# A change to a kernel

A Trainium2 kernel in Tile. Each change is traced through the code before it is run; then its result is given, and at the end why.

## The inputs

From the reference program:

~~~python
D_MODEL = 1024
BATCH = 1
SEQ = 1024
DEPTH = 1
POOL_WINDOWS = (2, 4, 8, 16)
POOL_WIDTH = D_MODEL // 2
POOL_GROUP = POOL_WIDTH // len(POOL_WINDOWS)
N_HEADS = 8
QK_NOPE = 64
QK_ROPE = 32
QK_HEAD = QK_NOPE + QK_ROPE
V_HEAD = 64
ATTN_WIDTH = N_HEADS * V_HEAD
Q_LORA = D_MODEL // 4
KV_LORA = D_MODEL // 8
MIX_WIDTH = POOL_WIDTH + ATTN_WIDTH
IN_SPLITS = (POOL_WIDTH, POOL_WIDTH, Q_LORA, KV_LORA, QK_ROPE, ATTN_WIDTH)
IN_WIDTH = sum(IN_SPLITS)
ROPE_THETA = 10000.0
Q_BLOCK = 128
EPS = 1e-6
kernel_name = "hybrid_pool_mla_adaln_encoder_layer"
_drawn_inputs = setup_inputs
def setup_inputs(seed: int = 0) -> dict:
    key = jax.random.key(seed)
    ks = jax.random.split(key, 20)
    L, D = DEPTH, D_MODEL
    nrm = lambda k, shape, fan: jax.random.normal(k, shape, jnp.float32) * fan ** -0.5
    gain = lambda k, shape: 1.0 + 0.05 * jax.random.normal(k, shape, jnp.float32)
    return {
        "x": jax.random.normal(ks[0], (BATCH, SEQ, D), jnp.float32),
        "c": jax.random.normal(ks[1], (BATCH, D), jnp.float32),
        "positions": jnp.tile(jnp.arange(SEQ, dtype=jnp.int32)[None, :], (BATCH, 1)),
        "ada_w": nrm(ks[2], (L, D, 3 * D), D) * 0.5,
        "ada_b": 0.02 * jax.random.normal(ks[3], (L, 3 * D), jnp.float32),
        "norm_g": gain(ks[4], (L, D)),
        "w_in": nrm(ks[5], (L, D, IN_WIDTH), D),
        "pool_w": nrm(ks[6], (L, len(POOL_WINDOWS), POOL_GROUP, POOL_GROUP), POOL_GROUP),
        "pool_scale": gain(ks[7], (L, POOL_WIDTH)),
        "g_q_lat": gain(ks[8], (L, Q_LORA)),
        "w_uq": nrm(ks[9], (L, Q_LORA, N_HEADS * QK_HEAD), Q_LORA),
        "g_kv_lat": gain(ks[10], (L, KV_LORA)),
        "w_ukv": nrm(ks[11], (L, KV_LORA, N_HEADS * (QK_NOPE + V_HEAD)), KV_LORA),
        "g_qnorm": gain(ks[12], (L, QK_HEAD)),
        "g_knorm": gain(ks[13], (L, QK_HEAD)),
        "w_out": nrm(ks[14], (L, MIX_WIDTH, D), MIX_WIDTH),
    }
def setup_inputs(seed=0):
    import zlib
    import numpy as np
    out = dict(_drawn_inputs(seed))
    spreads = {}
    factors = {'ada_b': 5.407,
     'norm_g': 5.913,
     'pool_scale': 8.0,
     'g_q_lat': 8.0,
     'w_uq': 4.902,
     'g_kv_lat': 8.0,
     'g_qnorm': 8.0,
     'g_knorm': 8.0}
    for name, (base, spread) in spreads.items():
        noise = np.random.default_rng([zlib.crc32(name.encode()), seed]).standard_normal(out[name].shape)
        drawn = base * np.exp(spread * noise) if base else spread * noise
        out[name] = __import__('jax').numpy.asarray(drawn.astype(out[name].dtype))
    for name, factor in factors.items():
        out[name] = (out[name] * factor).astype(out[name].dtype)
    return out
~~~

## The kernel

This version passes the check below. Parts that the changes do not touch are left out, as marked.

~~~python
from contextlib import ExitStack
import concourse.bass as bass
import concourse.tile as tile
from concourse import mybir
from concourse._compat import with_exitstack
from concourse.masks import make_identity
F32 = mybir.dt.float32
F32R = mybir.dt.float32r
F16 = mybir.dt.float16
I32 = mybir.dt.int32
AF = mybir.ActivationFunctionType
ALU = mybir.AluOpType
AX = mybir.AxisListType
PSUM = bass.MemoryType.PSUM
P = 128
S = 1024
D = 1024
NK = 8
H = 8
LAT = 416
HD = 96
HW = 97
VW = 130
EPS = 1e-6
WINDOWS = (2, 4, 8, 16)
MAGIC = 12582912.0
TWO_PI_PARTS = (6.28125, 0.001934051513671875, 1.255422830581665e-06, 2.430839973754928e-10)
INV_2PI = 0.15915494309189535
GC = 384
XH = 5
XS = (0, 1)
YX = (1, 2)
SMK = 0
SQ = 512
TBK = 4
YS = (7, 8, 9)
GTG = ("xl5", "xh6", "xl6", "xh7")
Y67 = (("xh0", "xl0"), ("xh2", "xl2"))
RT = ("xh4", "xl4", "xh5", "xh3")
LN2 = 0.6931471805599453
SM_AB, SM_NG, SM_GL, SM_PS, SM_INV, SM_EDGE, SM_N = 0, 24, 32, 35, 39, 55, 119
@with_exitstack
def body(ctx, tc, small, cond, xT, ada_sc, ada_sh, ada_gt, w_lat, w_fm, pool_w, w_uq, w_ukv, gains, pos, w_out, out):
    nc = tc.nc
    V, A, G, T, SY = nc.vector, nc.scalar, nc.gpsimd, nc.tensor, nc.sync
    def f32(ap):
        return ap.bitcast(F32)
    cp = ctx.enter_context(tc.tile_pool(name="const", bufs=1))
    wp = ctx.enter_context(tc.tile_pool(name="wring", bufs=2))
    xp = ctx.enter_context(tc.tile_pool(name="xsplit", bufs=1))
    def const(shape, name, dt=F32):
        return cp.tile(shape, dt, tag=name, name=name)
    sm = const([P, SM_N], "small")
    adab_s = sm[:, SM_AB:SM_AB + 24]
    ng_s = sm[:, SM_NG:SM_NG + 8]
# ... lines 56 to 58 left out
    edge_s = sm[:, SM_EDGE:SM_EDGE + 64]
    ident = const([P, P], "ident")
    make_identity(nc, ident)
    identr = const([P, P], "identr", F32R)
    V.tensor_copy(identr, ident)
    ones = const([P, P], "ones")
    V.memset(ones, 1.0)
    ebias = const([P, 1], "ebias")
    V.memset(ebias, 6.0 * LN2)
    ab1 = const([P, NK], "ab1")
    a_col = const([P, NK], "a_col")
    shift = const([P, NK], "shift")
    gate = const([P, NK], "gate")
    rstd = const([P, NK], "rstd")
    rb = const([P, S], "rb")
    bias_fm = const([P, 12], "bias_fm")
    vsc = const([P, 1], "vsc")
    ksc = const([P, 1], "ksc")
    esc = const([P, 1], "esc")
    xh = [xp.tile([P, S], F32R, tag=f"xh{k}", name=f"xh{k}") for k in range(NK)]
    xl = [xp.tile([P, S], F32R, tag=f"xl{k}", name=f"xl{k}") for k in range(NK)]
    def mod_col(dst, w, cb):
        V.scalar_tensor_tensor(w, w, 1.0, cb, ALU.mult, ALU.mult, accum_out=dst)
    def rsqrt0(y, v):
        V.tensor_scalar(y.bitcast(I32), v.bitcast(I32), 1, None, ALU.logical_shift_right)
        V.tensor_scalar(y.bitcast(I32), y.bitcast(I32), -1.0, 1597463007.0, ALU.mult, ALU.add)
    def rsqrt_(tmp, dst, ssq, n, d):
        v, t = tmp[:, 0, :n], tmp[:, 1, :n]
        V.tensor_scalar(v, ssq, 1.0 / d, EPS, ALU.mult, ALU.add)
        rsqrt0(dst, v)
        for _ in range(3):
            V.tensor_tensor(t, dst, dst, ALU.mult)
            V.scalar_tensor_tensor(t, t, -0.5, v, ALU.mult, ALU.mult)
            V.scalar_tensor_tensor(dst, t, 1.5, dst, ALU.add, ALU.mult)
    pre = ctx.enter_context(ExitStack())
    bank = pre.enter_context(tc.tile_pool(name="psB", bufs=7, space=PSUM))
    smallp = pre.enter_context(tc.tile_pool(name="psC", bufs=1, space=PSUM))
    def bk(name):
        return bank.tile([P, 512], F32, tag="b", name=name)
    def sbk(name):
        return smallp.tile([P, 512], F32, tag="sm", name=name)
    fm_ps = {}
    def fm_weights(i):
        raw = wp.tile([P, NK, P], F32, tag="raw", name=f"fraw{i}")
        SY.dma_start(raw, w_fm[i])
        hi = wp.tile([P, NK, P], F32R, tag="whi", name=f"whi{i}")
        lo = wp.tile([P, NK, P], F32R, tag="wlo", name=f"wlo{i}")
        for k in range(NK):
            ak = a_col[:, k:k + 1]
            A.activation(hi[:, k, :], raw[:, k, :], AF.Copy, scale=ak)
            V.scalar_tensor_tensor(lo[:, k, :], raw[:, k, :], ak, f32(hi[:, k, :]), ALU.mult, ALU.subtract)
        return raw, hi, lo
    def fm_bias(i, pb):
        G.tensor_tensor(pb, pb, shift.unsqueeze(2).broadcast_to([P, NK, P]), ALU.mult)
        for n in (4, 2, 1):
            G.tensor_tensor(pb[:, :n], pb[:, :n], pb[:, n:2 * n], ALU.add)
        psb = sbk(f"psb{i}")
        T.matmul(psb[:, 0:1], pb[:, 0, :], ones[:, 0:1], start=True, stop=True)
        V.tensor_copy(bias_fm[:, i:i + 1], psb[:, 0:1])
    def fm_mm(i, hi, lo, k0=0, k1=NK):
        if k0 == 0:
            fm_ps[i] = [bk(f"fps{i}_{n}") for n in range(2)]
        ps = fm_ps[i]
        for k in range(k0, k1):
            for j, (w, x_) in enumerate(((hi, xh), (hi, xl), (lo, xh))):
                for n in range(2):
                    T.matmul(ps[n], w[:, k, :], x_[k][:, n * 512:(n + 1) * 512],
                             start=(k == 0 and j == 0), stop=(k == NK - 1 and j == 2))
        return ps
    fm_w = {}
    def fm_tile(i):
        if i not in fm_w:
            fm_w[i] = fm_weights(i)
        raw, hi, lo = fm_w.pop(i)
        if i + 1 < 12:
            fm_w[i + 1] = fm_weights(i + 1)
        ps = fm_mm(i, hi, lo)
        fm_bias(i, raw)
        return ps
    tab = ctx.enter_context(ExitStack())
    tb = tab.enter_context(tc.tile_pool(name="tab", bufs=1, side="right"))
    TA = tb.tile([P, NK, 32], F32, tag="TA", name="TA")
    TB = tb.tile([P, NK, 32], F32, tag="TB", name="TB")
    krr = tb.tile([P, NK, 32], F32, tag="krr", name="krr")
    rqk = tb.tile([P, 2, NK, H], F32, tag="rqk", name="rqk")
    up = ctx.enter_context(ExitStack())
    mp = up.enter_context(tc.tile_pool(name="mid", bufs=1, side="right"))
    lat = mp.tile([P, NK, LAT], F32, tag="lat", name="lat")
    rlat = mp.tile([P, 2, NK], F32, tag="rlat", name="rlat")
    gn = rb[:, 704:896].rearrange("p (i c) -> p i c", i=2)
    ggk = mp.tile([P, 64], F32, tag="ggk", name="ggk")
    gqr, gkr = gn[:, 0, 64:], gn[:, 1, 64:]
    KA = krr
    KB = mp.tile([P, NK, 32], F32, tag="KB", name="KB")
    pos_i = mp.tile([P, NK], I32, tag="pos_i", name="pos_i")
    posf = mp.tile([P, NK], F32, tag="posf", name="posf")
    wu_tags = ("wuqh", "wuql", "wkvh", "wkvl")
    with ExitStack() as pa:
        ap = pa.enter_context(tc.tile_pool(name="pA", bufs=1))
        cb = ap.tile([P, D], F32, tag="cb", name="cb")
# ... lines 159 to 161 left out
        wlh = [ap.tile([P, LAT], F32R, tag=f"wlh{k}", name=f"wlh{k}") for k in range(NK)]
        wll = [ap.tile([P, LAT], F32R, tag=f"wll{k}", name=f"wll{k}") for k in range(NK)]
        wlr = [ap.tile([P, LAT], F32, tag=f"wlr{k}", name=f"wlr{k}") for k in range(NK)]
        sumsq = ap.tile([P, S], F32, tag="sumsq", name="sumsq")
        a_raw = ap.tile([P, NK], F32, tag="a_raw", name="a_raw")
        sh_raw = ap.tile([P, NK], F32, tag="sh_raw", name="sh_raw")
        NT1 = 7
        lps = [bk(f"lps{t}") for t in range(NT1)]
        def lat_mm(ps, t, k, passes=(0, 1, 2)):
            ts_ = slice(t * P, (t + 1) * P)
            for i in passes:
                l, r = ((xh, wlh), (xh, wll), (xl, wlh))[i]
                T.matmul(ps[:, :LAT], l[k][:, ts_], r[k], start=(k == 0 and i == 0),
                         stop=(k == NK - 1 and i == 2))
        ascs = []
        for k in range(NK):
            pool, tag = (wp, "raw") if k in (0, 1, 6, 7) else (mp, wu_tags[k - 2])
            ascs.append(pool.tile([P, D], F32, tag=tag, name=f"asc{k}"))
        def lat_prep(k):
            xr = ap.tile([P, S], F32, tag="xr", name=f"xr{k}", bufs=3)
# ... lines 182 to 191 left out
            G.tensor_tensor(xl[k], xr, f32(xh[k]), ALU.subtract)
            A.activation(wlh[k], wlr[k], AF.Copy, scale=a_col[:, k:k + 1])
            V.scalar_tensor_tensor(wll[k], wlr[k], a_col[:, k:k + 1], f32(wlh[k]), ALU.mult, ALU.subtract)
            return xr
        def lat_sq(k, xr):
            if k == 0:
                A.activation(sumsq, xr, AF.Square)
            else:
                sq = ap.tile([P, S], F32, tag="sq", name=f"sq{k}", bufs=2)
                A.activation(sq, xr, AF.Square)
                for eng, c_ in ((V, slice(0, SQ)), (G, slice(SQ, S))):
                    eng.tensor_tensor(sumsq[:, c_], sumsq[:, c_], sq[:, c_], ALU.add)
        def small_loads():
            SY.dma_start(gn, gains)
            SY.dma_start(pos_i, pos)
        def tables():
            V.tensor_tensor(ggk, gn[:, 0, 0:64], gn[:, 1, 0:64], ALU.mult)
            gm = rb[:, 512:704].rearrange("p (i c) -> p i c", i=3)
            p2 = ap.tile([P, 4], F32, tag="p2", name="p2")
            for i, g_ in enumerate((ggk, gqr, gkr)):
                n = g_.shape[1]
                V.scalar_tensor_tensor(gm[:, i, :n], g_, -1.0, g_, ALU.mult, ALU.max)
                V.tensor_reduce(p2[:, i:i + 1], gm[:, i, :n], AX.X, ALU.max)
            V.tensor_scalar(p2[:, 0:3], p2[:, 0:3], 1e-15, 1e15, ALU.max, ALU.min)
            V.tensor_scalar(p2[:, 0:3].bitcast(I32), p2[:, 0:3].bitcast(I32), 0x7F800000, None, ALU.bitwise_and)
            V.tensor_tensor(p2[:, 3:4], p2[:, 1:2], p2[:, 2:3], ALU.mult)
            V.tensor_tensor(p2[:, 3:4], p2[:, 3:4], p2[:, 0:1], ALU.max)
            V.tensor_scalar(esc, p2[:, 3:4], 1.0 / 1024.0, None, ALU.mult)
            V.reciprocal(ksc, p2[:, 3:4])
            V.tensor_scalar(ksc, ksc, 8.0, None, ALU.mult)
            V.tensor_scalar(gkr, gkr, p2[:, 1:2], None, ALU.mult)
            V.reciprocal(p2[:, 1:2], p2[:, 1:2])
            V.tensor_scalar(gqr, gqr, p2[:, 1:2], None, ALU.mult)
            ang, kk, sn, cs = (rb[:, j * P:j * P + P].rearrange("p (t c) -> p t c", t=NK) for j in range(4))
            V.tensor_copy(posf, pos_i)
            V.tensor_tensor(ang, posf.unsqueeze(2).broadcast_to([P, NK, 16]),
                            inv_s.unsqueeze(1).broadcast_to([P, NK, 16]), ALU.mult)
            for m in (4096.0, 1.0):
                V.tensor_scalar(kk, ang, INV_2PI / m, MAGIC, ALU.mult, ALU.add)
                V.tensor_scalar(kk, kk, MAGIC, None, ALU.subtract)
                for part in TWO_PI_PARTS:
                    V.scalar_tensor_tensor(ang, kk, -part * m, ang, ALU.mult, ALU.add)
            V.tensor_scalar(ang, ang, 3.1415925, -3.1415925, ALU.min, ALU.max)
            V.scalar_tensor_tensor(kk, ang, -1.0, ang, ALU.mult, ALU.max)
            V.tensor_scalar(kk, kk, -1.0, 1.5707963267948966, ALU.mult, ALU.add)
            A.activation(sn, ang, AF.Sin)
            A.activation(cs, kk, AF.Sin)
            for ta, tb_, g in ((TA, TB, gqr), (KA, KB, gkr)):
                for hf in range(2):
                    c_ = slice(hf * 16, hf * 16 + 16)
                    gb = g[:, c_].unsqueeze(1).broadcast_to([P, NK, 16])
                    V.tensor_tensor(ta[:, :, c_], cs, gb, ALU.mult)
                    V.tensor_tensor(tb_[:, :, c_], sn, gb, ALU.mult)
        xrs = {0: lat_prep(0)}
        for k in range(NK):
# ... lines 247 to 262 left out
        rsqrt_(ap.tile([P, 2, NK], F32, tag="rx", name="rx"), rstd, pst[:, :NK], NK, D)
# ... lines 264 to 267 left out
        for d in range(NK):
            if d < 4:
                ash = mp.tile([P, D], F32, tag=wu_tags[d], name=f"ash{d}")
            elif d < 7:
                ash = ap.tile([P, D], F32, tag="xr", name=f"ash{d}", bufs=3)
            else:
                ash = ap.tile([P, D], F32, tag="sq", name=f"ash{d}", bufs=2)
# ... lines 275 to 279 left out
        for t in range(NK):
            dg = ap.tile([P, P], F32, tag="dg", name=f"dg{t}", bufs=3)
# ... lines 282 to 289 left out
        lacc = ap.tile([P, LAT], F32, tag="lacc", name="lacc")
# ... lines 291 to 300 left out
        for t in range(NK):
            V.scalar_tensor_tensor(lat[:, t, :], lat[:, t, :], rstd[:, t:t + 1], lbias, ALU.mult, ALU.add)
            for j, (c0, c1) in enumerate(((0, 256), (256, 384))):
                jk = ap.tile([P, 256], F32, tag="ljk", name=f"ljk{t}{j}", bufs=2)
                A.activation(jk[:, :c1 - c0], lat[:, t, c0:c1], AF.Square, accum_out=lssq[:, j, t:t + 1])
        wuqh = mp.tile([P, 2, 768], F32R, tag="wuqh", name="wuqh")
        wuql = mp.tile([P, 2, 768], F32R, tag="wuql", name="wuql")
        wkvh = mp.tile([P, 1024], F32R, tag="wkvh", name="wkvh")
        wkvl = mp.tile([P, 1024], F32R, tag="wkvl", name="wkvl")
        for k in range(2):
            uqr = ap.tile([P, 768], F32, tag="xr", name=f"uqr{k}", bufs=3)
# ... lines 312 to 315 left out
        ukr = ap.tile([P, 1024], F32, tag="xr", name="ukr", bufs=3)
        SY.dma_start(ukr, w_ukv)
        A.activation(wkvh, ukr, AF.Copy, scale=glat_s[:, 2:3])
        V.scalar_tensor_tensor(wkvl, ukr, glat_s[:, 2:3], f32(wkvh), ALU.mult, ALU.subtract)
        rsqrt_(cp.tile([P, 2, NK], F32, tag="rq", name="rq"), rlat[:, 0, :], lssq[:, 0, :], NK, 256)
        rsqrt_(cp.tile([P, 2, NK], F32, tag="rk", name="rk"), rlat[:, 1, :], lssq[:, 1, :], NK, 128)
        sqv = ap.tile([P, 512], F32, tag="sq", name="sqv", bufs=2)
        A.activation(sqv, ukr[:, 512:], AF.Square, scale=glat_s[:, 2:3])
        pv = sbk("pv")
        T.matmul(pv, ones, sqv, start=True, stop=True)
# ... lines 326 to 333 left out
    qp = ctx.enter_context(tc.tile_pool(name="qkv", bufs=1, reuse_waits="tile"))
    QT = qp.tile([P, NK, H, HD], F32, tag="QT", name="QT")
    KT = qp.tile([P, NK, H, HD], F32, tag="KT", name="KT")
    VT = qp.tile([P, NK, H, VW], F16, tag="VT", name="VT")
    G.memset(VT[:, :, :, 64:65], 1.0)
    yp = [qp.tile([P, S], F32, tag="yp0", name="yp0")]
    upl = up.enter_context(tc.tile_pool(name="pU", bufs=1, side="right"))
    ssq = upl.tile([P, 2, NK, H], F32, tag="ssq", name="ssq")
    kr2 = upl.tile([P, NK], F32, tag="kr2", name="kr2")
    rkv = upl.tile([P, NK], F32, tag="rkv", name="rkv")
    V.tensor_scalar(rkv, rlat[:, 1, :], vsc, None, ALU.mult)
    def rope_key():
        V.tensor_tensor(KA, lat[:, :, 384:416], KA, ALU.mult)
        V.tensor_tensor(KB, lat[:, :, 384:416], KB, ALU.mult)
        V.tensor_tensor(krr[:, :, 0:16], KA[:, :, 0:16], KB[:, :, 16:32], ALU.subtract)
        V.tensor_tensor(krr[:, :, 16:32], KA[:, :, 16:32], KB[:, :, 0:16], ALU.add)
    def rb_mul(dst, ps):
        for n in range(2):
            V.tensor_tensor(dst[:, n * 512:(n + 1) * 512], ps[n], rb[:, n * 512:(n + 1) * 512], ALU.mult)
    def up_tr(t):
        pt = sbk(f"pt{t}")
        for j in range(3):
            T.transpose(pt[:, j * P:(j + 1) * P], lat[:, t, j * P:(j + 1) * P], ident)
        lth = upl.tile([P, 3, P], F32R, tag="lth", name=f"lth{t}", bufs=2)
        ltl = upl.tile([P, 3, P], F32R, tag="ltl", name=f"ltl{t}", bufs=2)
        p3 = pt[:, :384].rearrange("p (j c) -> p j c", j=3)
        A.activation(lth, p3, AF.Copy)
        V.tensor_tensor(ltl, p3, f32(lth), ALU.subtract)
        return lth, ltl
    def up_tok(t, lth, ltl):
# ... lines 364 to 384 left out
        A.activation(pkv[0], pkv[0], AF.Square, scale=rk)
# ... lines 386 to 389 left out
        jk = upl.tile([P, 32], F32, tag="jk", name=f"jk{t}", bufs=2)
        A.activation(jk, lat[:, t, 384:416], AF.Square, accum_out=kr2[:, t:t + 1])
    def up_norm():
        V.tensor_tensor(ssq[:, 1], ssq[:, 1], kr2.unsqueeze(2).broadcast_to([P, NK, H]), ALU.add)
        tmp = upl.tile([P, 2, P], F32, tag="lth", name="rh", bufs=2)
        rsqrt_(tmp, rqk.rearrange("p a t h -> p (a t h)"), ssq.rearrange("p a t h -> p (a t h)"), 2 * NK * H, 96)
        V.tensor_scalar(rqk[:, 0], rqk[:, 0], 128.0 * HD ** -0.5, None, ALU.mult)
        V.tensor_scalar(rqk[:, 1], rqk[:, 1], ksc, None, ALU.mult)
    rb_mul(yp[0], fm_ps[0])
    raw, hi, lo = fm_w.pop(1)
# ... lines 400 to 406 left out
        nxt = up_tr(t + 1) if t + 1 < NK else None
        up_tok(t, *lt)
        lt = nxt
    A.activation(yp[0], yp[0], AF.Silu, bias=bias_fm[:, 0:1])
# ... lines 411 to 413 left out
    gp = ctx.enter_context(tc.tile_pool(name="gates", bufs=1, reuse_waits="tile"))
    yp += [gp.tile([P, S], F32, tag=f"yp{i}", name=f"yp{i}") for i in range(1, 4)]
    dpx = ctx.enter_context(ExitStack())
    dp = dpx.enter_context(tc.tile_pool(name="pD", bufs=1, side="right", reuse_waits="tile"))
    def pool_sums(gi, ps):
        w = WINDOWS[gi]
        u = dp.tile([P, S + 16], F32, tag="t0", name=f"u{gi}")
# ... lines 421 to 424 left out
        A.activation(uc, uc, AF.Identity, bias=bias_fm[:, 2 * gi + 1:2 * gi + 2])
        s_ = gp.tile([P, S + 16], F32, tag="gT0", name=f"s{gi}_0")
        G.tensor_tensor(s_[:, 1:S + 15], u[:, 0:S + 14], u[:, 1:S + 15], ALU.add)
        lo_, m = 1, 1
        for lev in range(gi):
            n_ = gp.tile([P, S + 16], F32, tag=f"gT{1 - lev % 2}", name=f"s{gi}_{lev + 1}")
# ... lines 431 to 439 left out
        dh = gp.tile([P, S], F32R, tag="gT2", name=f"dh{gi}")
        dl = gp.tile([P, S], F32R, tag="gT3", name=f"dl{gi}")
# ... lines 442 to 444 left out
    def pool_map(gi, dh, dl):
        pwr = dp.tile([P, P], F32, tag="pwr", name=f"pwr{gi}")
        SY.dma_start(pwr, pool_w[gi])
        pwh = dp.tile([P, P], F32R, tag="pwh", name=f"pwh{gi}")
        pwl = dp.tile([P, P], F32R, tag="pwl", name=f"pwl{gi}")
# ... lines 450 to 458 left out
    def up_tail(t):
        V.tensor_tensor(QT[:, t], QT[:, t], rqk[:, 0, t, :].unsqueeze(2).broadcast_to([P, H, HD]), ALU.mult)
        V.tensor_tensor(KT[:, t, :, 0:64], KT[:, t, :, 0:64],
                        rqk[:, 1, t, :].unsqueeze(2).broadcast_to([P, H, 64]), ALU.mult)
        V.tensor_tensor(KT[:, t, :, 64:], krr[:, t, :].unsqueeze(1).broadcast_to([P, H, 32]),
                        rqk[:, 1, t, :].unsqueeze(2).broadcast_to([P, H, 32]), ALU.mult)
        ra = dp.tile([P, H, 32], F32, tag="ra", name=f"ra{t}")
        rbt = dp.tile([P, H, 32], F32, tag="rbt", name=f"rbt{t}")
        V.tensor_tensor(ra, QT[:, t, :, 64:], TA[:, t, :].unsqueeze(1).broadcast_to([P, H, 32]), ALU.mult)
        V.tensor_tensor(rbt, QT[:, t, :, 64:], TB[:, t, :].unsqueeze(1).broadcast_to([P, H, 32]), ALU.mult)
        V.tensor_tensor(QT[:, t, :, 64:80], ra[:, :, 0:16], rbt[:, :, 16:32], ALU.subtract)
        V.tensor_tensor(QT[:, t, :, 80:96], ra[:, :, 16:32], rbt[:, :, 0:16], ALU.add)
# ... lines 471 to 477 left out
        ps = fm_tile(2 * gi + 1) if gi else fm_ps[1]
# ... lines 479 to 486 left out
    def gate_tile(i, ps):
        gT[i] = gp.tile([P, S], F32, tag=f"gT{i}", name=f"gT{i}")
        rb_mul(gT[i], ps)
        A.activation(gT[i], gT[i], AF.Silu, bias=bias_fm[:, 8 + i:9 + i])
    gate_tile(0, fm_tile(8))
    ps = fm_tile(9)
# ... lines 493 to 497 left out
    dp = dpx.enter_context(tc.tile_pool(name="pD2", bufs=1, side="right", reuse_waits="tile"))
    ep = ctx.enter_context(tc.tile_pool(name="pE", bufs=2, reuse_waits="tile"))
    qs, ks, mx = {}, {}, {}
    rs = [bk, bk]
    srcs = {}
    def src_init(b, tiles):
        srcs[b] = tiles
        for w in range(2):
            V.memset(tiles[w][:, :, :, 0:1], 0.0)
            V.memset(tiles[w][:, :, :, HW:], 0.0)
        V.memset(tiles[1][:, 0, :, 0:1], 1.0)
    def conv_hi(h, w, t0=0, t1=NK):
        V.tensor_copy(srcs[h % 2][w][:, 0, t0:t1, 1:HW], (QT, KT)[w][:, t0:t1, h, :])
    def conv_lo(h, w, eng, t0=0, t1=NK):
        s_ = srcs[h % 2][w]
        eng.tensor_tensor(s_[:, 1, t0:t1, 1:HW], (QT, KT)[w][:, t0:t1, h, :], s_[:, 0, t0:t1, 1:HW], ALU.subtract)
    def turn(h, w):
        if h == 0:
            d_ = (dp.tile([P, 2, S], F16, tag="t2", name="q0") if w == 0 else
                  dp.tile([P, 2, S], F16, tag="t3", name="k0"))
        else:
            d_ = xp.tile([P, 2, S], F16, tag=f"x{'hl'[w]}{h % 3}", name=f"{'qk'[w]}{h}")
        SY.dma_start_transpose(d_.rearrange("p a (t c) -> p (a t) c", c=P),
                               srcs[h % 2][w].rearrange("p a t c -> p (a t c)"))
        (qs, ks)[w][h] = (d_[:, 0], d_[:, 1])
    def prep_max(h, qt, n, r=None):
        if qt == 0 and n == 0:
            mx[h] = ep.tile([P, NK, 2], F32, tag="mx", name=f"mx{h}")
        ps = rs[n if r is None else r](f"rs{h}{qt}{n}")
        T.matmul(ps, qs[h][0][:HW, qt * P:(qt + 1) * P], ks[h][0][:HW, n * 512:(n + 1) * 512],
                 start=True, stop=True)
        V.tensor_reduce(mx[h][:, qt, n:n + 1], ps, AX.X, ALU.max)
    nms = {}
    def prep_nm(h, hf):
        nms[h, hf] = ep.tile([P, 4], F32R, tag="nm", name=f"nm{h}{hf}")
        V.tensor_reduce(nms[h, hf], mx[h][:, hf * 4:hf * 4 + 4, :], AX.X, ALU.max, negate=True)
    def prep_row(h, hf):
        nm = nms[h, hf]
        ps = rs[0](f"row{h}{hf}")
        for i in range(4):
            T.matmul(ps[0:1, i * P:(i + 1) * P], nm[:, i:i + 1], identr, start=True, stop=True)
        A.activation(qs[h][0][0:1, hf * 512:hf * 512 + 512], ps[0:1, :], AF.Copy)
    src_init(0, [dp.tile([P, 2, NK, P], F16, tag=f"t{w}", name=f"src0{w}") for w in range(2)])
    for w in (1, 0):
        conv_hi(0, w)
        conv_lo(0, w, V)
        turn(0, w)
    gate_tile(2, fm_tile(10))
    raw, hi, lo = fm_w.pop(11)
    for j in range(8):
        ps = fm_mm(11, hi, lo, j, j + 1)
        if j >= 2:
            prep_max(0, j - 2, 0)
            prep_max(0, j - 2, 1)
        if j == 4:
            src_init(1, [xp.tile([P, 2, NK, P], F16, tag=f"x{a}3", name=f"src1{a}") for a in "hl"])
            for w in (1, 0):
                conv_hi(1, w)
                conv_lo(1, w, G)
                turn(1, w)
        if j == 5:
            prep_nm(0, 0)
        if j == 6:
            prep_row(0, 0)
    fm_bias(11, raw)
    gT[3] = gp.tile([P, S], F32, tag="gT3", name="gT3")
    rb_mul(gT[3], ps)
    pre.close()
    ctx.enter_context(tc.manual_schedule())
    stp = ctx.enter_context(tc.tile_pool(name="psS", bufs=2, space=PSUM, reuse_waits="tile"))
    avp = ctx.enter_context(tc.tile_pool(name="psV", bufs=1, space=PSUM, reuse_waits="tile"))
    rsp = ctx.enter_context(tc.tile_pool(name="psR", bufs=1, space=PSUM, reuse_waits="tile"))
    rs[0] = lambda name: rsp.tile([P, 512], F32, tag="rx", name=name)
    rs[1] = lambda name: rsp.tile([P, 512], F32, tag="ry", name=name)
    slots = {"p": ["xh4", "xl4", "xh5"], "a": ["xl5", "xh6", "xl6", "xh7"]}
    cnt = [0]
    jobs = [(h, st_ // 4, st_ % 4) for h in range(H) for st_ in range(8)]
    stt, pfs, pas = {}, {}, {}
    def scores(i, n):
        h, hf, kp = jobs[i]
        if n == 0:
            stt[i] = stp.tile([P, 2, 512], F32, tag="st", name=f"st{h}{hf}{kp}")
        qh_, ql_ = qs[h]
        kh_, kl_ = ks[h]
        c_ = slice(hf * 512, hf * 512 + 512)
        kt = kp * 2 + n
        for a, (l, r) in enumerate(((kh_, qh_), (kh_, ql_), (kl_, qh_))):
            T.matmul(stt[i][:, n, :], l[:HW, kt * P:(kt + 1) * P], r[:HW, c_], start=(a == 0), stop=(a == 2))
    def expo(i):
        h, hf, kp = jobs[i]
        pfs[i] = xp.tile([P, 2, 512], F32, tag=slots["p"][i % 3], name=f"p{h}{hf}{kp}")
        A.activation(pfs[i], stt.pop(i), AF.Exp, bias=ebias, scale=esc)
    def p_hi(i):
        h, hf, kp = jobs[i]
        pas[i] = xp.tile([P, 2, 2, 512], F16, tag=slots["a"][i % 4], name=f"ph{h}{hf}{kp}")
        A.activation(pas[i][:, 0], pfs[i], AF.Copy)
    def p_lo(i, eng, c_):
        eng.tensor_tensor(pas[i][:, 1, :, c_], pfs[i][:, :, c_], pas[i][:, 0, :, c_], ALU.subtract)
    avt = {}
    opair = {}
    def attend(i, n):
        h, hf, kp = jobs[i]
        if kp == 0 and n == 0:
            avt[0] = avp.tile([P, 2, 512], F32, tag="av", name=f"av{h}{hf}")
        kt = kp * 2 + n
        pa_ = pas[i]
        for qt in range(4):
            o_ = avt[0][:, qt // 2, (qt % 2) * 256:(qt % 2) * 256 + 129]
            first = kt == 0 and qt % 2 == 0
            T.matmul(o_, pa_[:, 0, n, qt * P:(qt + 1) * P], VT[:, kt, h, 0:129], start=first, stop=False,
                     skip_group_check=True)
            T.matmul(o_[:, 0:65], pa_[:, 1, n, qt * P:(qt + 1) * P], VT[:, kt, h, 0:65], start=False,
                     stop=kt == NK - 1, skip_group_check=True)
    ovs = {}
    def out_copy(i):
        h, hf, kp = jobs[i]
        a4 = avt[0].rearrange("p b (i c) -> p (b i) c", i=2)
        ov = ovs[h, hf] = rb[:, hf * 512:hf * 512 + 260].rearrange("p (i c) -> p i c", i=4)
        A.activation(ov, a4[:, :, 64:129], AF.Copy)
        V.tensor_tensor(ov[:, :, 1:], a4[:, :, 0:64], ov[:, :, 1:], ALU.add)
    def out_norm(i):
        h, hf, kp = jobs[i]
        ov = ovs.pop((h, hf))
        rec = ep.tile([P, 4, 1], F32, tag="rec", name=f"rec{h}{hf}")
        V.tensor_scalar(rec, ov[:, :, 0:1], vsc, None, ALU.mult)
        V.reciprocal(rec, rec)
        if h % 2 == 0 and hf == 0:
            opair[0] = xp.tile([P, 2, 4, P], F32, tag="xl7", name=f"op{h}")
        V.tensor_tensor(opair[0][:, hf, :, (h % 2) * 64:(h % 2) * 64 + 64], ov[:, :, 1:],
                        rec.broadcast_to([P, 4, 64]), ALU.mult)
    last = []
    def out_tr(i, pt=None):
        h, hf, kp = jobs[i]
        pt = rs[0](f"yt{h}{hf}") if pt is None else pt
        for j in range(4):
            T.transpose(pt[:, j * P:(j + 1) * P], opair[0][:, hf, j, :], ident)
        c_ = slice(hf * 512, hf * 512 + 512)
        if h < H - 1:
            V.tensor_tensor(gT[h // 2][:, c_], pt, gT[h // 2][:, c_], ALU.mult)
        else:
            if hf == 0:
                last.append(dp.tile([P, S], F32, tag="t3", name="ylast"))
            V.tensor_copy(last[0][:, c_], pt)
    yh, yl = [None] * NK, [None] * NK
    yq, yk = [], []
    def y_split(k, halves=(0, 1), parts=(0, 1)):
        if not yq:
            yq.append(qp.tile([P, 6, S], F32R, tag="QT", name="yq"))
            yk.append(qp.tile([P, 6, S], F32R, tag="KT", name="yk"))
        if 0 in halves and 0 in parts and k < 6:
            t_, j = (yq, yk)[k // 3][0], 2 * (k % 3)
            yh[k], yl[k] = t_[:, j], t_[:, j + 1]
        elif 0 in halves and 0 in parts:
            yh[k] = xp.tile([P, S], F32R, tag=Y67[k - 6][0], name=f"yh{k}")
            yl[k] = xp.tile([P, S], F32R, tag=Y67[k - 6][1], name=f"yl{k}")
        y = (yp + gT)[k]
        c_ = slice(halves[0] * 512, halves[-1] * 512 + 512)
        if 0 in parts:
            A.activation(yh[k][:, c_], y[:, c_], AF.Copy)
        if 1 in parts:
            V.tensor_tensor(yl[k][:, c_], y[:, c_], f32(yh[k][:, c_]), ALU.subtract)
    ow = {}
    def out_load(d):
        raw = wp.tile([P, NK, P], F32, tag="raw", name=f"oraw{d}")
        SY.dma_start(raw, w_out[d])
        ow[d] = [raw]
    def out_split(d, halves=(0, 1), parts=(0, 1), eng=V):
        if 0 in halves and 0 in parts:
            ow[d].append(wp.tile([P, NK, P], F32R, tag="whi", name=f"ohi{d}"))
            ow[d].append(wp.tile([P, NK, P], F32R, tag="wlo", name=f"olo{d}"))
        raw, hi, lo = ow[d]
        c_ = slice(halves[0] * 4, halves[-1] * 4 + 4)
        if 0 in parts:
            A.activation(hi[:, c_], raw[:, c_], AF.Copy)
        if 1 in parts:
            eng.tensor_tensor(lo[:, c_], raw[:, c_], f32(hi[:, c_]), ALU.subtract)
    gc = {}
    def gate_cols(d):
        agt = xp.tile([P, D], F32, tag=GTG[d % 4], name=f"agt{d}")
        SY.dma_start(agt, ada_gt[d])
        gc[d] = agt
    extra = {}
    XE = G
    def at(h, step, f, *a):
        extra.setdefault((h, step), []).append((f, a))
    at(4, 0, out_load, 0)
    at(4, 0, out_load, 1)
    for n in range(2):
        for part in range(2):
            for d in range(2):
                at(XH + d, XS[part] + 4 * n, out_split, d, (n,), (part,), XE)
            at(6 + n, YX[part] + 4 - 4 * n, y_split, 0, (n,), (part,))
    xr, ps = {}, {}
    def res_load(d):
        xr[d] = xp.tile([P, S], F32, tag=RT[d % 4], name=f"xres{d}")
        SY.dma_start(xr[d], xT[d])
    def new(d):
        if d % 3:
            t_ = stp.tile([P, 2, 512], F32, tag="st", name=f"ops{d}")
            ps[d] = [t_[:, 0], t_[:, 1]]
        else:
            ps[d] = [rs[n](f"ops{d}_{n}") for n in range(2)]
    def fill(d, k0, k1, ns=(0, 1)):
        hi, lo = ow[d][1:]
        for k in range(k0, k1):
            for j, (w_, y_) in enumerate(((hi, yh), (hi, yl), (lo, yh))):
                for n in ns:
                    T.matmul(ps[d][n], w_[:, k, :], y_[k][:, n * 512:(n + 1) * 512],
                             start=(k == 0 and j == 0), stop=(k == NK - 1 and j == 2))
    def out_end(d, n):
        c_ = slice(n * 512, n * 512 + 512)
        V.scalar_tensor_tensor(xr[d][:, c_], ps[d][n], gate[:, d:d + 1], xr[d][:, c_], ALU.mult, ALU.add)
        if d == NK - 1:
            SY.dma_start(out[d][:, c_], xr[d][:, c_])
        elif n:
            SY.dma_start(out[d], xr[d])
    at(7, 8, new, 0)
    for k in range(3):
        at(7, 8 + k, fill, 0, k, k + 1)
    for k in range(1, 4):
        at(7, YS[k - 1], y_split, k)
    LAG = 3
    ONE = (3, 7)
    for i in range(len(jobs) + LAG + 1):
        live = i < len(jobs)
        h, step = i // 8, i % 8
        a_ = i - LAG
        av_ok = 0 <= a_ < len(jobs)
        nxt = h + 1 < H
        mh, mq = (h, step + 6) if step < 2 else (h + 1, step - 2)
        do_max = live and mh < H
        if live:
            scores(i, 0)
        if live and step == 3:
            prep_row(h, 1)
        if live and step == 7 and nxt:
            prep_row(h + 1, 0)
        if do_max:
            prep_max(mh, mq, 0, 1 if step in ONE else 0)
        if live and h + 2 < H and step >= 4:
            c_ = (1 - (step - 4) // 2, step % 2 * 4, step % 2 * 4 + 4)
            conv_hi(h + 2, *c_)
            conv_lo(h + 2, c_[0], G, *c_[1:])
            if step % 2:
                turn(h + 2, c_[0])
        if 0 <= a_ - 1 < len(jobs) and jobs[a_ - 1][2] == 3:
            out_norm(a_ - 1)
        if live:
            scores(i, 1)
            expo(i)
        if av_ok:
            attend(a_, 0)
        if 0 <= i - 2 < len(jobs):
            p_lo(i - 2, V, slice(GC, 512))
            pfs.pop(i - 2)
        if do_max:
            prep_max(mh, mq, 1, 1)
            if mq in (3, 7):
                prep_nm(mh, mq // 4)
        if 0 <= a_ - 2 < len(jobs) and jobs[a_ - 2][2] == 3 and jobs[a_ - 2][0] % 2:
            out_tr(a_ - 2, None if live else stp.tile([P, 2, 512], F32, tag="st", name="yt7")[:, 0])
        if av_ok:
            attend(a_, 1)
            if jobs[a_][2] == 3:
                out_copy(a_)
            pas.pop(a_)
        if 0 <= i - 1 < len(jobs):
            p_hi(i - 1)
            p_lo(i - 1, G, slice(0, GC))
        for f, a in extra.pop((min(h, H - 1), i - 8 * min(h, H - 1)), []):
            f(*a)
    assert not extra
    for k in range(4, 7):
        y_split(k)
    fill(0, 3, 7)
    out_tr(len(jobs) - 1, avp.tile([P, 2, 512], F32, tag="av", name="ytl")[:, 0])
    A.activation(gT[3], gT[3], AF.Silu, bias=bias_fm[:, 11:12])
    cb2 = dp.tile([P, D], F32, tag="t0", name="cb2")
    SY.dma_start(cb2, cond)
    A.activation(cb2, cb2, AF.Silu)
    V.tensor_tensor(gT[3], last[0], gT[3], ALU.mult)
    y_split(7)
    for d in range(2):
        res_load(d)
# ... lines 782 to 784 left out
    new(1)
    fill(1, 0, 4)
    fill(0, 7, 8)
    for d in range(NK):
        mod_col(gate[:, d:d + 1], gc.pop(d), cb2)
        if d + 4 < NK:
            gate_cols(d + 4)
        if d == 3:
            out_split(2)
    V.tensor_tensor(gate, gate, adab_s[:, 16:24], ALU.add)
    fill(1, 4, 8)
    for d in range(2, NK):
        if d + 1 < NK:
# ... lines 798 to 815 left out
_INV = [1.0, 0.5623413324356079, 0.3162277638912201, 0.17782793939113617, 0.10000000149011612,
# ... lines 817 to 822 left out
    def cols(v):
        return v.reshape(-1, P).T
# ... lines 825 to 856 left out
def kernel(**inputs):
# ... lines 858 to 864 left out
    for name, a in arrays.items():
        feed[f"in_{name}"] = a
        args.append(nc.dram_tensor(f"in_{name}", a.shape, mybir.dt.from_np(a.dtype), kind="ExternalInput").ap())
    args.append(nc.dram_tensor("out_0_dram", (NK, P, S), F32, kind="ExternalOutput").ap())
# ... lines 869 to 873 left out
~~~

## The check

Each version is built for the chip and then run in the instruction-level simulator with its race detector on. The run must end, and the outputs must be finite and agree with the reference within bounds. A version can fail by a data race, a semaphore race, a deadlock, NaN or inf, wrong values, a read of memory that it has not written, or a refusal by the build. The simulator fills memory that was never written with NaN and refuses most reads of bytes that still belong to an earlier tile. Tile gives a tile its slot at its first write; tiles of one tag take their slots in the order in which the code first writes them, while other ready work may be reordered; a deadlock over slots is found when the kernel is built.

## Change 1, to the kernel above

~~~diff
--- before.py
+++ after.py
@@ -27,16 +27,20 @@
 TWO_PI_PARTS = (6.28125, 0.001934051513671875, 1.255422830581665e-06, 2.430839973754928e-10)
 INV_2PI = 0.15915494309189535
 GC = 384
-XH = 5
+XH = 6
 XS = (0, 1)
 YX = (1, 2)
 SMK = 0
 SQ = 512
 TBK = 4
-YS = (7, 8, 9)
+YS = (8, 9, 10, 11, 12, 13)
+NF = 6
+LAG = 6
+RR = (1,)
+RS = 4
+ONE = ()
 GTG = ("xl5", "xh6", "xl6", "xh7")
-Y67 = (("xh0", "xl0"), ("xh2", "xl2"))
-RT = ("xh4", "xl4", "xh5", "xh3")
+RT = ("xh4", "xl4", "xh5", "xh1")
 LN2 = 0.6931471805599453
 SM_AB, SM_NG, SM_GL, SM_PS, SM_INV, SM_EDGE, SM_N = 0, 24, 32, 35, 39, 55, 119
 @with_exitstack
@@ -75,6 +79,7 @@
     vsc = const([P, 1], "vsc")
     ksc = const([P, 1], "ksc")
     esc = const([P, 1], "esc")
+    nesc = const([P, 1], "nesc")
     xh = [xp.tile([P, S], F32R, tag=f"xh{k}", name=f"xh{k}") for k in range(NK)]
     xl = [xp.tile([P, S], F32R, tag=f"xl{k}", name=f"xl{k}") for k in range(NK)]
     def mod_col(dst, w, cb):
@@ -217,6 +222,7 @@
             V.tensor_tensor(p2[:, 3:4], p2[:, 1:2], p2[:, 2:3], ALU.mult)
             V.tensor_tensor(p2[:, 3:4], p2[:, 3:4], p2[:, 0:1], ALU.max)
             V.tensor_scalar(esc, p2[:, 3:4], 1.0 / 1024.0, None, ALU.mult)
+            V.tensor_scalar(nesc, p2[:, 3:4], -1.0 / 1024.0, None, ALU.mult)
             V.reciprocal(ksc, p2[:, 3:4])
             V.tensor_scalar(ksc, ksc, 8.0, None, ALU.mult)
             V.tensor_scalar(gkr, gkr, p2[:, 1:2], None, ALU.mult)
@@ -522,21 +528,21 @@
         (qs, ks)[w][h] = (d_[:, 0], d_[:, 1])
     def prep_max(h, qt, n, r=None):
         if qt == 0 and n == 0:
-            mx[h] = ep.tile([P, NK, 2], F32, tag="mx", name=f"mx{h}")
+            mx[h] = ep.tile([P, 4, 2], F32, tag="mx", name=f"mx{h}")
         ps = rs[n if r is None else r](f"rs{h}{qt}{n}")
         T.matmul(ps, qs[h][0][:HW, qt * P:(qt + 1) * P], ks[h][0][:HW, n * 512:(n + 1) * 512],
                  start=True, stop=True)
         V.tensor_reduce(mx[h][:, qt, n:n + 1], ps, AX.X, ALU.max)
     nms = {}
-    def prep_nm(h, hf):
-        nms[h, hf] = ep.tile([P, 4], F32R, tag="nm", name=f"nm{h}{hf}")
-        V.tensor_reduce(nms[h, hf], mx[h][:, hf * 4:hf * 4 + 4, :], AX.X, ALU.max, negate=True)
-    def prep_row(h, hf):
-        nm = nms[h, hf]
-        ps = rs[0](f"row{h}{hf}")
+    def prep_nm(h):
+        nms[h] = ep.tile([P, 4], F32R, tag="nm", name=f"nm{h}")
+        V.tensor_reduce(nms[h], mx[h], AX.X, ALU.max, negate=True)
+    def prep_row(h):
+        nm = nms[h]
+        ps = rs[0](f"row{h}")
         for i in range(4):
             T.matmul(ps[0:1, i * P:(i + 1) * P], nm[:, i:i + 1], identr, start=True, stop=True)
-        A.activation(qs[h][0][0:1, hf * 512:hf * 512 + 512], ps[0:1, :], AF.Copy)
+        A.activation(qs[h][0][0:1, 0:512], ps[0:1, :], AF.Copy)
     src_init(0, [dp.tile([P, 2, NK, P], F16, tag=f"t{w}", name=f"src0{w}") for w in range(2)])
     for w in (1, 0):
         conv_hi(0, w)
@@ -546,7 +552,7 @@
     raw, hi, lo = fm_w.pop(11)
     for j in range(8):
         ps = fm_mm(11, hi, lo, j, j + 1)
-        if j >= 2:
+        if 2 <= j < 6:
             prep_max(0, j - 2, 0)
             prep_max(0, j - 2, 1)
         if j == 4:
@@ -556,9 +562,9 @@
                 conv_lo(1, w, G)
                 turn(1, w)
         if j == 5:
-            prep_nm(0, 0)
+            prep_nm(0)
         if j == 6:
-            prep_row(0, 0)
+            prep_row(0)
     fm_bias(11, raw)
     gT[3] = gp.tile([P, S], F32, tag="gT3", name="gT3")
     rb_mul(gT[3], ps)
@@ -569,54 +575,89 @@
     rsp = ctx.enter_context(tc.tile_pool(name="psR", bufs=1, space=PSUM, reuse_waits="tile"))
     rs[0] = lambda name: rsp.tile([P, 512], F32, tag="rx", name=name)
     rs[1] = lambda name: rsp.tile([P, 512], F32, tag="ry", name=name)
-    slots = {"p": ["xh4", "xl4", "xh5"], "a": ["xl5", "xh6", "xl6", "xh7"]}
-    cnt = [0]
     jobs = [(h, st_ // 4, st_ % 4) for h in range(H) for st_ in range(8)]
-    stt, pfs, pas = {}, {}, {}
+    stt, pfs, pas, pts, bps = {}, {}, {}, {}, {}
+    ring = [0]
+    def a_tile(shape, name):
+        pool, tag = ((xp, "xl5"), (xp, "xh6"), (xp, "xl6"), (xp, "xh7"),
+                     (wp, "whi"), (wp, "wlo"), (wp, "whi"), (wp, "wlo"))[ring[0] % 8]
+        ring[0] += 1
+        return pool.tile(shape, F16, tag=tag, name=name)
     def scores(i, n):
-        h, hf, kp = jobs[i]
+        h, hf, j = jobs[i]
         if n == 0:
-            stt[i] = stp.tile([P, 2, 512], F32, tag="st", name=f"st{h}{hf}{kp}")
+            if hf and j in RR:
+                stt[i] = [rs[m](f"st{h}{hf}{j}") for m in range(2)]
+            else:
+                t_ = stp.tile([P, 2, 512], F32, tag="st", name=f"st{h}{hf}{j}")
+                stt[i] = [t_[:, 0], t_[:, 1], t_]
         qh_, ql_ = qs[h]
         kh_, kl_ = ks[h]
-        c_ = slice(hf * 512, hf * 512 + 512)
-        kt = kp * 2 + n
-        for a, (l, r) in enumerate(((kh_, qh_), (kh_, ql_), (kl_, qh_))):
-            T.matmul(stt[i][:, n, :], l[:HW, kt * P:(kt + 1) * P], r[:HW, c_], start=(a == 0), stop=(a == 2))
+        if hf == 0:
+            kt = j * 2 + n
+            for a, (l, r) in enumerate(((kh_, qh_), (kh_, ql_), (kl_, qh_))):
+                T.matmul(stt[i][n], l[:HW, kt * P:(kt + 1) * P], r[:HW, 0:512], start=(a == 0), stop=(a == 2))
+            return
+        qt = 4 + j
+        for a, (l, r) in enumerate(((qh_, kh_), (qh_, kl_), (ql_, kh_))):
+            T.matmul(stt[i][n], l[:HW, qt * P:(qt + 1) * P], r[:HW, n * 512:(n + 1) * 512],
+                     start=(a == 0), stop=(a == 2))
+        if n == 0:
+            bps[i] = ep.tile([P, 2], F32, tag="bp", name=f"bp{h}{j}")
+        V.tensor_reduce(bps[i][:, n:n + 1], stt[i][n], AX.X, ALU.max)
+        if n == 1:
+            b_ = bps[i]
+            V.tensor_scalar(b_[:, 0:1], b_[:, 0:1], b_[:, 1:2], nesc, ALU.max, ALU.mult)
+            V.tensor_scalar(b_[:, 0:1], b_[:, 0:1], 6.0 * LN2, None, ALU.add)
     def expo(i):
-        h, hf, kp = jobs[i]
-        pfs[i] = xp.tile([P, 2, 512], F32, tag=slots["p"][i % 3], name=f"p{h}{hf}{kp}")
-        A.activation(pfs[i], stt.pop(i), AF.Exp, bias=ebias, scale=esc)
+        h, hf, j = jobs[i]
+        pfs[i] = xp.tile([P, 2, 512], F32, tag=("xh4", "xl4", "xh5")[i % 3], name=f"p{h}{hf}{j}")
+        st = stt.pop(i)
+        bias = bps.pop(i)[:, 0:1] if hf else ebias
+        if len(st) == 3:
+            A.activation(pfs[i], st[2], AF.Exp, bias=bias, scale=esc)
+        else:
+            for n in range(2):
+                A.activation(pfs[i][:, n], st[n], AF.Exp, bias=bias, scale=esc)
     def p_hi(i):
-        h, hf, kp = jobs[i]
-        pas[i] = xp.tile([P, 2, 2, 512], F16, tag=slots["a"][i % 4], name=f"ph{h}{hf}{kp}")
+        h, hf, j = jobs[i]
+        pas[i] = a_tile([P, 2, 2, 512], f"ph{h}{hf}{j}")
         A.activation(pas[i][:, 0], pfs[i], AF.Copy)
     def p_lo(i, eng, c_):
         eng.tensor_tensor(pas[i][:, 1, :, c_], pfs[i][:, :, c_], pas[i][:, 0, :, c_], ALU.subtract)
+    def p_turn(i):
+        h, hf, j = jobs[i]
+        if hf:
+            pts[i] = a_tile([P, 2 * NK, P], f"pt{h}{j}")
+            SY.dma_start_transpose(pts[i], pas.pop(i).rearrange("p a n c -> p (a n c)"))
     avt = {}
     opair = {}
     def attend(i, n):
-        h, hf, kp = jobs[i]
-        if kp == 0 and n == 0:
+        h, hf, j = jobs[i]
+        if j == 0 and n == 0:
             avt[0] = avp.tile([P, 2, 512], F32, tag="av", name=f"av{h}{hf}")
-        kt = kp * 2 + n
-        pa_ = pas[i]
-        for qt in range(4):
+        def acc(qt, kt, hi, lo):
             o_ = avt[0][:, qt // 2, (qt % 2) * 256:(qt % 2) * 256 + 129]
-            first = kt == 0 and qt % 2 == 0
-            T.matmul(o_, pa_[:, 0, n, qt * P:(qt + 1) * P], VT[:, kt, h, 0:129], start=first, stop=False,
-                     skip_group_check=True)
-            T.matmul(o_[:, 0:65], pa_[:, 1, n, qt * P:(qt + 1) * P], VT[:, kt, h, 0:65], start=False,
-                     stop=kt == NK - 1, skip_group_check=True)
+            T.matmul(o_, hi, VT[:, kt, h, 0:129], start=kt == 0 and qt % 2 == 0, stop=False, skip_group_check=True)
+            T.matmul(o_[:, 0:65], lo, VT[:, kt, h, 0:65], start=False, stop=kt == NK - 1, skip_group_check=True)
+        if hf == 0:
+            for qt in range(4):
+                c_ = slice(qt * P, (qt + 1) * P)
+                acc(qt, j * 2 + n, pas[i][:, 0, n, c_], pas[i][:, 1, n, c_])
+            if n:
+                pas.pop(i)
+        else:
+            for kt in range(4 * n, 4 * n + 4):
+                acc(j, kt, pts[i][:, kt], pts[i][:, NK + kt])
     ovs = {}
     def out_copy(i):
-        h, hf, kp = jobs[i]
+        h, hf, _ = jobs[i]
         a4 = avt[0].rearrange("p b (i c) -> p (b i) c", i=2)
         ov = ovs[h, hf] = rb[:, hf * 512:hf * 512 + 260].rearrange("p (i c) -> p i c", i=4)
         A.activation(ov, a4[:, :, 64:129], AF.Copy)
         V.tensor_tensor(ov[:, :, 1:], a4[:, :, 0:64], ov[:, :, 1:], ALU.add)
     def out_norm(i):
-        h, hf, kp = jobs[i]
+        h, hf, _ = jobs[i]
         ov = ovs.pop((h, hf))
         rec = ep.tile([P, 4, 1], F32, tag="rec", name=f"rec{h}{hf}")
         V.tensor_scalar(rec, ov[:, :, 0:1], vsc, None, ALU.mult)
@@ -627,7 +668,7 @@
                         rec.broadcast_to([P, 4, 64]), ALU.mult)
     last = []
     def out_tr(i, pt=None):
-        h, hf, kp = jobs[i]
+        h, hf, _ = jobs[i]
         pt = rs[0](f"yt{h}{hf}") if pt is None else pt
         for j in range(4):
             T.transpose(pt[:, j * P:(j + 1) * P], opair[0][:, hf, j, :], ident)
@@ -648,8 +689,9 @@
             t_, j = (yq, yk)[k // 3][0], 2 * (k % 3)
             yh[k], yl[k] = t_[:, j], t_[:, j + 1]
         elif 0 in halves and 0 in parts:
-            yh[k] = xp.tile([P, S], F32R, tag=Y67[k - 6][0], name=f"yh{k}")
-            yl[k] = xp.tile([P, S], F32R, tag=Y67[k - 6][1], name=f"yl{k}")
+            pool, th, tl = ((xp, "xh0", "xl0"), (dp, "t1", "t2"))[k - 6]
+            yh[k] = pool.tile([P, S], F32R, tag=th, name=f"yh{k}")
+            yl[k] = pool.tile([P, S], F32R, tag=tl, name=f"yl{k}")
         y = (yp + gT)[k]
         c_ = slice(halves[0] * 512, halves[-1] * 512 + 512)
         if 0 in parts:
@@ -663,8 +705,9 @@
         ow[d] = [raw]
     def out_split(d, halves=(0, 1), parts=(0, 1), eng=V):
         if 0 in halves and 0 in parts:
-            ow[d].append(wp.tile([P, NK, P], F32R, tag="whi", name=f"ohi{d}"))
-            ow[d].append(wp.tile([P, NK, P], F32R, tag="wlo", name=f"olo{d}"))
+            for m, tag in enumerate(("whi", "wlo")):
+                ow[d].append(xp.tile([P, NK, P], F32R, tag=f"x{'hl'[m]}{3 - d}", name=f"o{tag}{d}") if d < 2 else
+                             wp.tile([P, NK, P], F32R, tag=tag, name=f"o{tag}{d}"))
         raw, hi, lo = ow[d]
         c_ = slice(halves[0] * 4, halves[-1] * 4 + 4)
         if 0 in parts:
@@ -712,64 +755,60 @@
         elif n:
             SY.dma_start(out[d], xr[d])
     at(7, 8, new, 0)
-    for k in range(3):
+    for k in range(NF):
         at(7, 8 + k, fill, 0, k, k + 1)
-    for k in range(1, 4):
+    for k in range(1, 7):
         at(7, YS[k - 1], y_split, k)
-    LAG = 3
-    ONE = (3, 7)
     for i in range(len(jobs) + LAG + 1):
         live = i < len(jobs)
         h, step = i // 8, i % 8
         a_ = i - LAG
         av_ok = 0 <= a_ < len(jobs)
-        nxt = h + 1 < H
-        mh, mq = (h, step + 6) if step < 2 else (h + 1, step - 2)
-        do_max = live and mh < H
+        do_max = live and step < 4 and h + 1 < H
+        e_ = i - 1 if 0 <= i - 1 < len(jobs) else None
         if live:
             scores(i, 0)
-        if live and step == 3:
-            prep_row(h, 1)
-        if live and step == 7 and nxt:
-            prep_row(h + 1, 0)
         if do_max:
-            prep_max(mh, mq, 0, 1 if step in ONE else 0)
-        if live and h + 2 < H and step >= 4:
-            c_ = (1 - (step - 4) // 2, step % 2 * 4, step % 2 * 4 + 4)
+            prep_max(h + 1, step, 0, 1 if step in ONE else 0)
+        if live and h + 2 < H and step < 4:
+            c_ = (1 - step // 2, step % 2 * 4, step % 2 * 4 + 4)
             conv_hi(h + 2, *c_)
             conv_lo(h + 2, c_[0], G, *c_[1:])
             if step % 2:
                 turn(h + 2, c_[0])
         if 0 <= a_ - 1 < len(jobs) and jobs[a_ - 1][2] == 3:
             out_norm(a_ - 1)
+        if e_ is not None and jobs[e_][1] == 0:
+            expo(e_)
+        if 0 <= i - 2 < len(jobs):
+            p_hi(i - 2)
+            p_lo(i - 2, G, slice(0, GC))
+        if e_ is not None and jobs[e_][1]:
+            expo(e_)
         if live:
             scores(i, 1)
-            expo(i)
         if av_ok:
             attend(a_, 0)
-        if 0 <= i - 2 < len(jobs):
-            p_lo(i - 2, V, slice(GC, 512))
-            pfs.pop(i - 2)
+        if 0 <= i - 3 < len(jobs):
+            p_lo(i - 3, V, slice(GC, 512))
+            pfs.pop(i - 3)
+            p_turn(i - 3)
         if do_max:
-            prep_max(mh, mq, 1, 1)
-            if mq in (3, 7):
-                prep_nm(mh, mq // 4)
+            prep_max(h + 1, step, 1, 1)
+            if step == 3:
+                prep_nm(h + 1)
+        if live and step == RS and h + 1 < H:
+            prep_row(h + 1)
         if 0 <= a_ - 2 < len(jobs) and jobs[a_ - 2][2] == 3 and jobs[a_ - 2][0] % 2:
             out_tr(a_ - 2, None if live else stp.tile([P, 2, 512], F32, tag="st", name="yt7")[:, 0])
         if av_ok:
             attend(a_, 1)
             if jobs[a_][2] == 3:
                 out_copy(a_)
-            pas.pop(a_)
-        if 0 <= i - 1 < len(jobs):
-            p_hi(i - 1)
-            p_lo(i - 1, G, slice(0, GC))
         for f, a in extra.pop((min(h, H - 1), i - 8 * min(h, H - 1)), []):
             f(*a)
     assert not extra
-    for k in range(4, 7):
-        y_split(k)
-    fill(0, 3, 7)
+    fill(0, NF, 7)
     out_tr(len(jobs) - 1, avp.tile([P, 2, 512], F32, tag="av", name="ytl")[:, 0])
     A.activation(gT[3], gT[3], AF.Silu, bias=bias_fm[:, 11:12])
     cb2 = dp.tile([P, D], F32, tag="t0", name="cb2")
~~~

### Trace

1. Hunks in order.
 - Constants: XH 6, YS 8..13, NF 6, LAG 6, RR (1,), RS 4, ONE (). Y67 goes, and RT[3] becomes xh1.
 - New const `nesc` [P,1], written in `tables`.
 - `prep_max/prep_nm/prep_row`: one half only. mx is [P,4,2]; only row columns 0:512 are written.
 - Preamble: prep_max for query tiles 0..3, then prep_nm and prep_row.
 - Main helpers: `a_tile` ring of eight slots (xl5, xh6, xl6, xh7, wp whi/wlo twice). Jobs with hf=1 put queries on partitions, take a row max into `bp`, exponentiate with a per-row bias, and transpose by DMA into `pts`.
 - `y_split`: k=6 in xh0/xl0, k=7 in dp t1/t2. `out_split`: d<2 in xh3/xl3 and xh2/xl2.
 - Loop: expo one iteration later, p_hi two, V p_lo and p_turn three, attend six. Conversions move to steps 0..3.
 - Tail: `fill(0, NF, 7)`.

2. Arithmetic of the hf=1 scores. `T.matmul(stt[i][n], l[:HW, qt * P:...], r[:HW, n * 512:...])` gives [128 queries, 512 keys], three passes into one bank. Does row 0 disturb it? Key hi row 0 is 1.0 and query row 0 is zero from `src_init`. prep_row writes only `[0:1, 0:512]`, while qt = 4..7 reads columns 512..1023, so row 0 adds zero. The bias is max(b0,b1)·nesc + 6 ln 2 with nesc = -esc. This matches hf=0, where -max sits in row 0 and `ebias` holds 6 ln 2. The largest p is about 64, which fits fp16.

3. Operand legality. `V.tensor_scalar(b_[:, 0:1], b_[:, 0:1], b_[:, 1:2], nesc, ALU.max, ALU.mult)` has two [P,1] scalars, both F32; the Trainium skill's VectorE page asks that two such scalars share a dtype. The reduce has one PSUM input. `nesc` is written in `tables` from p2[:,3:4], which stays unchanged after the max, long before the loop. The expo bias is a [P,1] F32 pointer.

4. Transpose layout. pas is [P,2,2,512] F16, flattened to 2048 columns: hi keys 0..1023, then lo. Into `pts` [P,16,P], block b holds columns b·128.., so hi is block kt and lo is block 8+kt. `acc(j, kt, pts[i][:, kt], pts[i][:, NK + kt])` agrees. Shapes equal those of `turn`. Both issue from SY, so there is a single transpose stream.

5. Accumulation in av. For hf=1, j=0 starts at kt=0 and clears bank 0's bits. j=1 has start False: its columns 256..384 have clear bits and are overwritten at kt=0, then added to. j=2 clears bank 1; j=3 follows as j=1 did. Could j=2's start damage j=0? It lies in another bank, so no. Each lo matmul touches 0:65, a subset of the hi columns. out_copy follows j=3.

6. The a ring: does any first write precede, in program order, the old tenant's last read? That could be a cycle under the manual schedule.
 - Allocation order: pas0..pas5 (0..5), pts4 6, pas6 7, pts5 8, pas7 9, pts6 10, pas8 11, pts7 12, pas9 13.
 - 8 (I=8) replaces pas0, read at 6. 9 (I=9) replaces pas1, read at 7. 10 (I=9) replaces pas2, read at 8. 11 (I=10) replaces pas3, read at 9.
 - 12 (I=10): pas4, 7. 13 (I=11): pas5, 8. 14 pas10 (I=12): pts4, 10. 15 (I=13): pas6, 9. 16 (I=14): pts5, 11.
 - 17 (I=15): pas7, 10. 18 (I=15): pts6, 12. 19 pas14 (I=16): pas8, 14. 20 (I=16): pts7, 13. 21 (I=17): pas9, 15. 22 (I=17): pas10, 16. 23 pas16 (I=18): pas11, 17.
 - 24..35 (I=18..26) replace tiles last read at 15, 16, 18, 17, 19, 18, 20, 22, 21, 23, 24, 25. The pattern repeats every 24.
 Every replacement comes at least one iteration after the last read; the wp tags have two buffers, as positions 4/6 and 5/7 need.

7. p ring of three. pfs[i] is written at i+1 and last read by V's p_lo at i+3; pfs[i+3] is written at i+4. bp, two buffers: written at i, last read by expo at i+1, reused at i+2 at the earliest.

8. PSUM: st 4 banks, av 2, rx 1, ry 1, in total 8. st: scores(i+2) at i+2 follows expo(i) at i+1. The RR job (step 5) takes rx after prep_row at step 4 and ry after prep_max at step 3. Its expo at step 6 frees both before out_tr at step 7 or prep_max at the next step 0. In head 7, job 61 frees them at i=62 and `new(0)` claims them at i=64. Could out_tr want rx afterwards? At i=67 it is not live and takes an st tile; job 63 takes av after the loop, and out_copy(63) ran at i=69.

9. qs/ks. prep_max(h+1) runs at steps 0..3, prep_nm at 3, prep_row at 4, all before scores(h+1). turn(h+2) at steps 1 and 3 replaces head h-1 in the same tag, last read at i=8h-1. Head 2 replaces the projection's xh2/xl2, finished before the loop. The conversions use srcs[h%2], whose former turn was two heads earlier.

10. Moved tail tiles. xh3/xl3 (src1) were last read by turn(7) at head 5 step 3; out_split(0) begins at head 6 step 0. xh2/xl2 held head 5, ending at i=47; out_split(1) begins at i=56. xh0/xl0 held head 6, ending at i=55; y_split(6) comes at i=69. t1 was last used by turn(6) in head 4 and t2 by head 0. xh1 held head 7's q, ending at i=63; res_load(3) is later. yq replaces QT at head 6 step 5; QT's last conversion is head 5 step 3.

11. Extras. The loop reaches i=70, key (7,14). fill(0,k) sits at step 8+k and y_split(k) at 7+k, so each operand is ready; step 13 is the last key, so `assert not extra` holds. y_split(6) needs gT[2], whose last out_tr (job 47) is at i=55. opair: out_tr of the old pair's last job is at 16p+23, the next pair's first out_norm at 16p+26.

12. Space. Visible bytes at the attention stage: const 6624, wp 24576, xp 65536, qp 69888, gp 28800, dp 16384, ep 256, which sum to 212064. Usable is about 208 KiB. Growth is nesc 32 + bp 64 - mx 64 = 32 bytes. The visible up-projection sum is 212384: 6624+24576+65536+3584+35200+69888 = 205408, plus upl 6976 in whole slots (512, 32, 32, 6144, 256). Tiles in the omitted part of `up_tok` and the projection stage cannot be counted, but only 32 bytes are added.

13. Weighing. No certain fault was met. The riskiest new access is the DMA transpose into ring slots shared with hf=0 tiles; step 6's table closes it, each replacement following `attend(a_, 1)` or `p_turn`. Smaller doubts are unseen lines naming a removed constant and the 32 bytes. The forecast is a pass.

Verdict before the run: it passes the check (chance of passing: 84 in 100).

### Result

The version passed the check.

## Why change 1 passed

A near version deadlocked:

~~~text
DeadlockException: Deadlock detected!
Tile owhi0_3898 (needed by I-3900, InstActivation from kernel.py::714) is waiting for a slot of tag 'xh2' of pool 'xsplit' (bufs=1); all of that tag's slots are held by q5_3336.
Tile st502_3945 (needed by I-3946, InstMatmult from kernel.py::599) is waiting for a slot of tag 'st' of pool 'psS' (bufs=2); all of that tag's slots are held by st500_3858, st501_3901.
If the tiles on a line above must be live at the same time, raise bufs= for their tag or give some of them another tag.
  line 908, in kernel: with _tile.TileContext(nc) as tc:
~~~

From that version to this one:

~~~diff
--- before.py
+++ after.py
@@ -28,5 +28,5 @@
 INV_2PI = 0.15915494309189535
 GC = 384
-XH = 5
+XH = 6
 XS = (0, 1)
 YX = (1, 2)
@@ -707,5 +707,5 @@
         if 0 in halves and 0 in parts:
             for m, tag in enumerate(("whi", "wlo")):
-                ow[d].append(xp.tile([P, NK, P], F32R, tag=f"x{'hl'[m]}{d + 2}", name=f"o{tag}{d}") if d < 2 else
+                ow[d].append(xp.tile([P, NK, P], F32R, tag=f"x{'hl'[m]}{3 - d}", name=f"o{tag}{d}") if d < 2 else
                              wp.tile([P, NK, P], F32R, tag=tag, name=f"o{tag}{d}"))
         raw, hi, lo = ow[d]
~~~

The easiest place to break is the output-weight split, which for d < 2 now takes `xsplit` tags instead of `wring`. The rule comes from the code and the message: a one-buffer tag's new tile deadlocks the build if its old tenant's last read waits for work that stands behind the new tile's first write in the manual order of that write's engine.

For h > 0, head h's query tile has tag `x{'hl'[w]}{h % 3}`, so q5 holds `xh2`. The scores of jobs 40 to 47 read it. In the near version `XH = 5` and `{d + 2}` put the first write of owhi0 into `xh2` at the end of i=40. Jobs 41 to 47 still had to read q5 behind it.

The message names exactly that wait. It also shows st502 starved by st500 and st501: expo(40) comes at i=41 on ScalarE, the engine of the blocked activation, so those st tiles stay held. Tile found this while building; no program existed.

Here `XH = 6` and `{3 - d}` give d=0 `xh3`/`xl3` from i=48, after turn(7)'s read of src1 at i=43. They give d=1 `xh2`/`xl2` from i=56, after q5's last read at i=47.

By the same order, `XH = 6` with the old tags would also be free, and `XH = 5` with the new tags would wait on src1 (both not run). The delay is therefore the deciding line.

On a chip. No chip run of this version is shown, and a pass in the simulator leaves that open.

The trace in hindsight. The forecast was right. Step 10 decided it: it gives `xh3`/`xl3` a last read at head 5 step 3 against a first write at head 6 step 0, and `xh2`/`xl2` i=47 against i=56. The near version violated the second, writing `xh2` at i=40; its `xh3` write, at i=48, kept the first.

One sentence of step 9 is too wide: at h=1, turn(3) takes `xh0`/`xl0` from the projection and not from head 0, whose tiles have `dp` tags `t2`/`t3`; the projection ended before the loop, so the conclusion stands. Step 6's table recounts, and step 12's sums of 212064 and 212384 recount.

Step 13 ranked the transpose ring as riskier than the moved weight tiles, where the near version broke. Step 12 could not count the left-out tiles, and step 13 left unseen uses of a removed constant open; the pass settles both for the build.

To carry over. When a change moves a tile onto a one-buffer tag under a manual schedule, find that tag's tenant by its index formula and place the tenant's last read before the new tile's first write in program order, redoing this if the start step moves.
